# A change to a kernel

A Trainium2 kernel in raw Bass. Each change is traced through the code before it is run; then its result is given, and at the end why.

## The inputs

From the reference program:

~~~python
D_MODEL = 1024
BATCH = 1
SEQ = 512
DEPTH = 1
HEAD_DIM = 64
N_HEADS_SB = 8
N_HEADS_FOX = 8
D_SB = N_HEADS_SB * HEAD_DIM
D_FOX = N_HEADS_FOX * HEAD_DIM
D_MIX = D_SB + D_FOX
D_IN = 3 * D_SB + 3 * D_FOX + N_HEADS_FOX
D_FF = 2816
D_PLE = 256
BLOCK_Q = 128
EPS = 1e-6
FFN_RES_WEIGHT = 0.5
FORGET_BIAS_INIT = 3.0
kernel_name = "hybrid_stickbreak_fox_macaron_block"
_drawn_inputs = setup_inputs
def setup_inputs(seed: int = 0) -> dict:
    key = jax.random.key(seed)
    ks = iter(jax.random.split(key, 32))
    def dense(shape, fan_in):
        return jax.random.normal(next(ks), (DEPTH,) + shape, jnp.float32) * (fan_in ** -0.5)
    def gain(dim):
        return 1.0 + 0.02 * jax.random.normal(next(ks), (DEPTH, dim), jnp.float32)
    inp = {}
    inp["x"] = jax.random.normal(next(ks), (BATCH, SEQ, D_MODEL), jnp.float32)
    inp["p"] = jax.random.normal(next(ks), (DEPTH, BATCH, SEQ, D_PLE), jnp.float32)
    inp["ffn1_pre_g"] = gain(D_MODEL)
    inp["ffn1_w_gate"] = dense((D_MODEL, D_FF), D_MODEL)
    inp["ffn1_w_up"] = dense((D_MODEL, D_FF), D_MODEL)
    inp["ffn1_w_down"] = dense((D_FF, D_MODEL), D_FF)
    inp["ffn1_post_g"] = gain(D_MODEL)
    inp["mix_pre_g"] = gain(D_MODEL)
    inp["w_in"] = dense((D_MODEL, D_IN), D_MODEL)
    inp["b_forget"] = FORGET_BIAS_INIT + 0.5 * jax.random.normal(next(ks), (DEPTH, N_HEADS_FOX), jnp.float32)
    inp["sb_group_g"] = gain(D_SB)
    inp["fox_group_g"] = gain(D_FOX)
    inp["w_out"] = dense((D_MIX, D_MODEL), D_MIX)
    inp["mix_post_g"] = gain(D_MODEL)
    inp["ffn2_pre_g"] = gain(D_MODEL)
    inp["ffn2_w_gate"] = dense((D_MODEL, D_FF), D_MODEL)
    inp["ffn2_w_up"] = dense((D_MODEL, D_FF), D_MODEL)
    inp["ffn2_w_down"] = dense((D_FF, D_MODEL), D_FF)
    inp["ffn2_post_g"] = gain(D_MODEL)
    inp["ple_pre_g"] = gain(D_MODEL)
    inp["w_ple_gate"] = dense((D_MODEL, D_MODEL), D_MODEL)
    inp["w_ple_proj"] = dense((D_PLE, D_MODEL), D_PLE)
    inp["ple_post_g"] = gain(D_MODEL)
    return inp
def setup_inputs(seed=0):
    import zlib
    import numpy as np
    out = dict(_drawn_inputs(seed))
    spreads = {}
    factors = {'ffn1_pre_g': 3.938,
     'ffn1_post_g': 5.565,
     'mix_pre_g': 3.333,
     'sb_group_g': 23.919,
     'fox_group_g': 24.442,
     'mix_post_g': 12.32,
     'ffn2_pre_g': 24.019,
     'ffn2_post_g': 37.685,
     'ple_pre_g': 33.9,
     'ple_post_g': 24.111}
    for name, (base, spread) in spreads.items():
        noise = np.random.default_rng([zlib.crc32(name.encode()), seed]).standard_normal(out[name].shape)
        drawn = base * np.exp(spread * noise) if base else spread * noise
        out[name] = __import__('jax').numpy.asarray(drawn.astype(out[name].dtype))
    for name, factor in factors.items():
        out[name] = (out[name] * factor).astype(out[name].dtype)
    return out
~~~

## The kernel

This version passes the check below. Parts that the changes do not touch are left out, as marked.

~~~python
import concourse.bass as bass
from concourse import mybir
from contextlib import ExitStack
P = 128
SEQ = 512
D = 1024
DC = D // P
FF = 2816
FC = FF // P
HEADS = 8
HD = 64
TILES = HEADS // 2
# ... lines 13 to 16 left out
GAINS = [("ffn1_pre_g", 8), ("ffn1_post_g", 8), ("mix_pre_g", 8), ("sb_group_g", 4), ("fox_group_g", 4),
         ("mix_post_g", 8), ("ffn2_pre_g", 8), ("ffn2_post_g", 8), ("ple_pre_g", 8)]
GAIN_AT = {}
GAIN_ROWS = 0
for _name, _rows in GAINS:
    GAIN_AT[_name] = GAIN_ROWS
    GAIN_ROWS += _rows
SLOTS = 4
STEP_UNITS = 8
STEPS = FC // 2
UP_UNITS = STEPS * STEP_UNITS
DOWN_UNITS = 2 * FC
TILE_UNITS = 12
PARTS = DC
PAIR_UNITS = 3
OUT_UNITS = PARTS + PAIR_UNITS * (DC // 2)
EARLY = 6
XIN_BANK = [4, 5, 6, 7] * 2
TAIL_STEPS = 2
BODY_STEPS = STEPS - TAIL_STEPS
TAIL_UNITS = 4 * TAIL_STEPS
PLE_UNITS = 20
U_UP = [0, UP_UNITS + DOWN_UNITS + TILES * TILE_UNITS + OUT_UNITS]
U_DOWN = [u + UP_UNITS for u in U_UP]
U_MIX = U_DOWN[0] + DOWN_UNITS
U_OUT = U_MIX + TILES * TILE_UNITS
U_PAIR = U_OUT + PARTS
PAIR_ORDER = [(0, 0), (1, 0), (0, 1), (0, 2), (1, 1), (1, 2), (2, 0), (2, 1), (2, 2), (3, 0), (3, 1), (3, 2)]
# ... lines 45 to 51 stand in the diff
Z_COLS = sum(Z_W)
PART_BANKS = [[(4,), (7, 4), (4,)], [(7,), (4, 0), (1,)]]
PART_AT = [[(0,), (1, 2), (3,)], [(4,), (5, 6), (7,)]]
PART_ROW = [2, 3, 4, 5, 6, 7, 0, 1]
EVICTED = PARTS - 2
T_PART = [2, 5]
BANK4_FREE = {2: 1, 3: 3, 5: 4}
L_AT = {3: (0, 0, 512), 2: (1, 0, 384), 0: (1, 384, 128), 1: (2, 0, 256)}
PROJ_BANK = [5, 6, 7, 4] * 2
GATE_BANK = [5, 6, 7, 4] * 2
XT_BANK = [1, 2, 3, 0] * 2
LAST_COLS = [slice(0, 256), slice(256, 512)]
LAST_BANK = 5
HALVES = [slice(0, 256), slice(256, 512)]
N_FFN1_PRE, N_FFN1_POST, N_MIX_PRE, N_SB, N_FOX, N_MIX_POST, N_FFN2_PRE, N_FFN2_POST, N_PLE_PRE = range(9)
SQ_AT = [0, 8, 17, 25, 29, 33, 42, 50, 59, 67]
ADD_AT = [0, 7, 12, 19, 23, 27, 32, 39, 44, 51]
SUM_AT = [0, 1, 3, 4, 5, 6, 8, 9, 11, 12]
HALVED = [N_FFN1_POST, N_MIX_POST, N_FFN2_POST]
ORDER = [range(8), [4, 5, 6, 7, 0, 1, 2, 3], range(8), range(8)]
FIRST_THREE = [(0, 0), (0, 1), (1, 0)]
SECOND_AHEAD = [(), (), (0,), (1, 2), (3,), (4,), (5, 6), (7,)]
def pair_unit(i, n):
    return U_PAIR + PAIR_ORDER.index((i, n))
def x_at(stage, k):
    return 9 * stage + k + 1
def build(nc, t, out):
    f32, f32r = mybir.dt.float32, mybir.dt.float32r
    ALU, ACT, AX = mybir.AluOpType, mybir.ActivationFunctionType, mybir.AxisListType.X
    MUL, ADD, SUB, MAX, MIN = ALU.mult, ALU.add, ALU.subtract, ALU.max, ALU.min
    def ds(start, size):
        return bass.ds(start, size)
    with ExitStack() as ctx:
        def sb(name, shape, dt=f32):
            return ctx.enter_context(nc.sbuf_tensor(name, shape, dt))
        def sem(name):
            return ctx.enter_context(nc.semaphore(name))
# ... lines 89 to 98 left out
        rms = sb("rms", [P, 2, SEQ])
# ... lines 100 to 117 left out
        o_sq = rms[:, 1, :]
# ... lines 119 to 137 left out
        hold = scratch[:, 0:3072].rearrange("p (c n) -> p c n", n=SEQ)
        el = scratch[:, 3072:4352]
        spf = scratch[:, 4352:5632]
        pr = scratch[:, 5632:6912]
        wf_raw = scratch[:, 6656:6720].rearrange("p (k n) -> p k n", n=HEADS)
        gains_in = scratch[0:GAIN_ROWS, 1536:1536 + P]
        const_in = scratch[:, 0:5 * P].rearrange("p (i n) -> p i n", n=P)
        scan_ones = rms[0:HEADS, 1, :]
        fz, fa, fl = (sq[0:HEADS, 0, :], sq[0:HEADS, 1, :], pr[0:HEADS, 0:SEQ])
        bank = [ctx.enter_context(nc.psum_tensor(f"bank{i}", [P, SEQ], f32)) for i in range(8)]
        Z, O_BANK, G_BANK, L_BANKS, T_BANK = bank[0:3], bank[3], bank[4], [bank[5], bank[6]], bank[7]
        PT_BANKS = [L_BANKS[1], L_BANKS[0], T_BANK]
        gains_loaded, b_loaded, wf_loaded, p_loaded = map(sem, ("gains_loaded", "b_loaded", "wf_loaded", "p_loaded"))
        first_gains_loaded = sem("first_gains_loaded")
        x_loaded = [sem(f"x_loaded{i}") for i in range(4)]
        raw_loaded = [sem(f"raw_loaded{i}") for i in range(SLOTS)]
        raw_loaded_2nd = [sem(f"raw_loaded_2nd{i}") for i in range(SLOTS)]
        w_hi, w_lo, w_used = sem("w_hi"), sem("w_lo"), sem("w_used")
        zeroed, consts, const_hi = sem("zeroed"), sem("consts"), sem("const_hi")
        gains_t, gains_ready, x_t = sem("gains_t"), sem("gains_ready"), sem("x_t")
        x_ready, xg_hi, xg_lo = sem("x_ready"), sem("xg_hi"), sem("xg_lo")
        squared, acc_zero, added, summed, ln_done, rms_ready = map(sem, (
            "squared", "acc_zero", "added", "summed", "ln_done", "rms_ready"))
        gate_out, up_out, silu_done, h_f, h_hi_s, h_lo_s = map(sem, (
            "gate_out", "up_out", "silu_done", "h_full", "h_hi", "h_lo"))
        y_done, y_copied, y_scaled = sem("y_done"), sem("y_copied"), sem("y_scaled")
# ... lines 164 to 169 stand in the diff
        z_done, absz, exp_z, lnz, sp_full, sp_hi, sp_lo, tri_done, a_exp, a_hi, a_lo = map(sem, (
            "z_done", "absz", "exp_z", "lnz", "sp_full", "sp_hi", "sp_lo", "tri_done", "a_exp", "a_hi", "a_lo"))
        l_done, neg_max, p_exp, rcp, p_scaled, pt_done, pt_hi, pt_lo = map(sem, (
            "l_done", "neg_max", "p_exp", "rcp", "p_scaled", "pt_done", "pt_hi", "pt_lo"))
        o_done, o_added, o_hi, o_out = sem("o_done"), sem("o_added"), sem("o_hi"), sem("o_out")
        o_half, k_doubled = sem("o_half"), sem("k_doubled")
        fx_doubled = [sem(f"fx_doubled{hh}") for hh in range(2)]
        part_hi, part_lo = sem("part_hi"), sem("part_lo")
        fox_done, y_half, y_out = sem("fox_done"), sem("y_half"), sem("y_out")
        p_t, p_copied, p_hi, p_lo = sem("p_t"), sem("p_copied"), sem("p_hi"), sem("p_lo")
        ple_loaded = [sem(f"ple_loaded{i}") for i in range(2)]
        ple_hi, ple_lo, g_post_loaded = sem("ple_hi"), sem("ple_lo"), sem("g_post_loaded")
        post_part = sem("post_part")
        e_done, e_copied, gate_done, sig_done, e_out, e_squared, eg_out = map(sem, (
            "e_done", "e_copied", "gate_done", "sig_done", "e_out", "e_squared", "eg_out"))
        pre_ln, pre_ready, post_sum, post_ln, post_ready = map(sem, (
            "pre_ln", "pre_ready", "post_sum", "post_ln", "post_ready"))
        xt_done, out_ready = sem("xt_done"), sem("out_ready")
        out_stored = [sem(f"out_stored{i}") for i in range(4)]
        block = ctx.enter_context(nc.Block())
        @block.sync
        def _(sp):
            def load_gains(names, loaded):
                for name, rows in names:
                    sp.dma_start(gains_in[GAIN_AT[name]:GAIN_AT[name] + rows, :],
# ... lines 195 to 202 left out
            def load_unit(u, slot, src, k, size=4 * P):
# ... lines 204 to 206 left out
                sp.dma_start(dst, src).then_inc(raw_loaded[slot], 16)
# ... lines 208 to 240 left out
            def load_ple(i, slot, src):
                if not isinstance(i, int) or i >= 2:
                    sp.wait_ge(ple_lo, i - 1)
                sp.dma_start(ple_raw[slot].unsqueeze(1), src).then_inc(ple_loaded[slot], 16)
# ... lines 245 to 291 left out
            def double_fx(tile):
# ... lines 293 to 295 left out
                for hh in range(2):
                    hd = 2 * tile + hh
                    sp.wait_ge(qk_hi, 8 * tile + 2 * hh + 6)
                    first = HD * (1 - hh)
                    sp.dma_start(plain(kf_twice[hh][others[hh], :]), plain(kf_twice[hh][halves[hh], :])).then_inc(fx_doubled[hh], 16)
                    sp.dma_start(plain(q_aug[hh][halves[hh], :]), plain(qf_both[hh][halves[hh], :])).then_inc(fx_doubled[hh], 16)
                    sp.dma_start(plain(q_aug[hh][first:first + 2, :]), plain(f4[hd:hd + 33:32, :])).then_inc(fx_doubled[hh], 16)
                    sp.dma_start(plain(k_aug[hh][first + 32:first + 34, :]),
                                 plain(f4[64 + hd:64 + hd + 33:32, :])).then_inc(fx_doubled[hh], 16)
            for tile in range(1, TILES):
                for j in range(TILE_UNITS):
# ... lines 307 to 311 left out
                    load_unit(U_MIX + TILE_UNITS * tile + j, j % SLOTS,
                              w_in[:, 4 * kh:4 * kh + 4, 512 * c + tile * P:512 * c + tile * P + P], 4)
            w_out = t["w_out"][0].rearrange("(k p) n -> p k n", p=P)
            for r in range(PARTS):
                if r == 5:
                    double_k(TILES - 1)
                    double_fx(TILES - 1)
                row = PART_ROW[r]
                load_unit(U_OUT + r, r % SLOTS, w_out[:, 0:TILES - 1, P * row:P * (row + 1)], TILES - 1, (TILES - 1) * P)
            for i, n in PAIR_ORDER:
                u = pair_unit(i, n)
                c = slice(2 * P * i, 2 * P * (i + 1))
                if n == 0:
                    load_unit(u, u % SLOTS, w_out[:, TILES - 1:TILES, c], 1, 2 * P)
                else:
                    load_unit(u, u % SLOTS, w_out[:, TILES + 2 * n - 2:TILES + 2 * n, c], 2)
# ... lines 328 to 344 left out
        def _(pool):
# ... lines 346 to 369 left out
            for hh in range(2):
                first = HD * (1 - hh)
                low, high = (slice(first + 32 * i, first + 32 * i + 32) for i in range(2))
# ... lines 373 to 383 left out
        def w_slot(p, slot, first, size=P):
            return w_r[:, p, slot, first:first + size]
# ... lines 386 to 388 left out
        def _(act):
            def split_hi(u, slot, after=None):
                if after is not None:
                    act.wait_ge(w_used, after)
                if isinstance(u, int):
                    act.wait_ge(raw_loaded[slot], 16 * (u // SLOTS + 1))
                    if U_MIX <= u < U_MIX + TILE_UNITS:
# ... lines 396 to 407 left out
            def squares(n, k, src, c=slice(0, SEQ)):
                if k >= 2:
                    act.wait_ge(added, ADD_AT[n] + max(1, k - 2))
                act.activation(sq[:, k % 2, c], src, ACT.Square).then_inc(squared, 1)
            def factor(n, slot, s_bank, count, half=0, c=slice(0, SEQ)):
                act.wait_ge(summed, SUM_AT[n] + half + 1)
                act.activation(rms[:, slot, c], s_bank[:, c], ACT.Ln, bias=eps_col[:, :], scale=1.0 / count).then_inc(ln_done, 1)
                act.wait_ge(ln_done, SUM_AT[n] + half + 1)
                act.activation(rms[:, slot, c], rms[:, slot, c], ACT.Exp, scale=-0.5).then_inc(rms_ready, 1)
# ... lines 417 to 419 left out
            def prep(stage, n, gain, used, between=None):
# ... lines 421 to 423 left out
                for i, k in enumerate(ORDER[stage]):
                    for h, c in enumerate(HALVES if i == 0 else (slice(0, SEQ),)):
                        act.wait_ge(x_ready, 9 * stage + h if i == 0 else x_at(stage, i))
                        act.activation(xg[:, 0, k, c], xT[:, k, c], ACT.Copy, scale=gains[:, g + k:g + k + 1]).then_inc(xg_hi, 1)
# ... lines 428 to 430 left out
            def up(f, pre_bank):
                n = N_FFN1_PRE if f == 0 else N_FFN2_PRE
                def step(s, first=False, p_copy=False):
                    for j in range(EARLY if first else 0, STEP_UNITS):
# ... lines 435 to 439 left out
                        if first and j == 6:
# ... lines 441 to 451 left out
                if f == 0:
                    step(0, first=True)
# ... lines 454 to 475 left out
            def down(f):
# ... lines 477 to 497 left out
                for j in range(4):
                    ahead(base, 0, 4, j)
                for m in range(4):
                    if m == 3:
                        act.wait_ge(w_used, base + 4)
                    else:
                        act.wait_ge(y_done, 6 * f + m + 1)
                    squares(n, m, bank[m + 4][:, :])
                for j in range(4, 7):
                    ahead(base, 0, 4, j)
                if f == 1:
                    for i in range(2):
                        split_ple(PLE_UNITS - 2 + i, i, base + 6)
                for m in range(4, 8):
                    if m == 7:
                        act.wait_ge(w_used, base + 8)
                        for h, c in enumerate(HALVES):
                            squares(n, 7, bank[3][:, c], c)
                    else:
                        act.wait_ge(y_done, 6 * f + m)
                        squares(n, m, bank[m - 4][:, :])
                ahead(base, 0, 4, 7)
                if f == 1:
                    act.wait_ge(w_lo, UNITS)
                    e_copy(0)
                    e_copy(1)
# ... lines 524 to 530 stand in the diff
                    act.activation(k[hh][halves[hh], :], hold[halves[hh], cq + 1, :], ACT.Copy).then_inc(qk_hi, 1)
            def v_split(tile, kind):
                act.wait_ge(v_t, 2 * tile + kind + 1)
                act.activation(v_r[kind][:, :, :, 0, :], v_source(kind), ACT.Copy).then_inc(v_hi, 1)
            def softplus(hd):
                for b in range(3):
                    e = el[:, 512 * b:512 * b + Z_W[b]]
                    act.wait_ge(z_done, 3 * hd + b + 1)
                    act.activation(e, Z[b][:, 0:Z_W[b]], ACT.Abs).then_inc(absz, 1)
                    act.wait_ge(absz, 3 * hd + b + 1)
                    act.activation(e, e, ACT.Exp, scale=-1.0).then_inc(exp_z, 1)
                    act.wait_ge(exp_z, 3 * hd + b + 1)
                    act.activation(e, e, ACT.Ln, bias=1.0).then_inc(lnz, 1)
                for b in range(3):
                    c = slice(512 * b, 512 * b + Z_W[b])
                    act.wait_ge(sp_full, 3 * hd + b + 1)
                    act.activation(sp_r[0][:, c], spf[:, c], ACT.Copy).then_inc(sp_hi, 1)
            def mixer_start():
                for j in range(EARLY, 9):
                    ahead(U_MIX, 0, TILE_UNITS, j)
                    if j == 7:
                        factor(N_MIX_PRE, 0, bank[2], D)
                    if j == EARLY:
                        act.wait_ge(wf_zero, 1)
                        act.wait_ge(wf_loaded, 16)
                        act.activation(wf_part[0], wf_raw, ACT.Copy).then_inc(wf_hi, 1)
# ... lines 557 to 562 left out
                act.activation(fa, fa, ACT.Exp, scale=-1.0).then_inc(f_act, 1)
                act.wait_ge(f_act, 2)
                act.activation(fa, fa, ACT.Ln, bias=1.0).then_inc(f_act, 1)
                ahead(U_MIX, 0, TILE_UNITS, 9)
# ... lines 567 to 570 left out
                act.activation(f4[64:64 + HEADS, :], plain(f4[0:HEADS, :]), ACT.Copy, scale=-1.0).then_inc(f_act, 1)
                act.wait_ge(f_step, 5)
                act.activation(f4[96:96 + HEADS, :], plain(f4[32:32 + HEADS, :]), ACT.Copy, scale=-1.0).then_inc(f_act, 1)
                softplus(0)
                ahead(U_MIX, 0, TILE_UNITS, 10)
                ahead(U_MIX, 0, TILE_UNITS, 11)
            def mixer_tile(j, more):
                for hh in range(2):
                    hd = 2 * j + hh
                    def unit(x):
                        if more:
                            ahead(U_MIX + TILE_UNITS, j, TILE_UNITS, 6 * hh + x)
# ... lines 583 to 588 left out
                    def softmax_exp(i, b):
                        lb, at, w = L_AT[b]
                        src = L_BANKS[lb % 2][:, at:at + w]
                        first = 512 * lb + at
                        act.wait_ge(neg_max, 4 * hd + (1, 3, 3, 4)[i])
                        act.activation(pr[:, first:first + w], src, ACT.Exp, bias=stat[:, 0, b:b + 1],
# ... lines 595 to 624 left out
                    def out_hi(kind, gain):
                        if hh == 0:
                            return
                        act.wait_ge(o_added, 2 * hd + kind + 2)
                        g = gains[:, ds(GAIN_AT[gain] + j, 1)]
                        act.activation(oT[0][:, ds(j + 4 * kind, 1), :], o_sum[:, kind, :].unsqueeze(1), ACT.Copy,
                                       scale=g).then_inc(o_hi, 1)
# ... lines 632 to 661 left out
            def first_hi(k):
                g = GAIN_AT["ffn1_pre_g"]
                act.wait_ge(x_t, k + 1)
                act.activation(xg[:, 0, k, :], bank[XIN_BANK[k]][:, :], ACT.Copy, scale=gains[:, g + k:g + k + 1]).then_inc(xg_hi, 1)
# ... lines 666 to 691 left out
            prep(1, N_MIX_PRE, "mix_pre_g", U_DOWN[0], early(U_MIX, TILE_UNITS))
            mixer_start()
            with act.Fori(0, TILES - 1) as j:
                mixer_tile(j, True)
            mixer_tile(TILES - 1, False)
# ... lines 697 to 725 left out
            act.activation(cols[:, 0, :], bank[0][:, 0:TB], ACT.Ln, bias=eps_col[:, :], scale=1.0 / D).then_inc(pre_ln, 1)
            act.wait_ge(pre_ln, 1)
            act.activation(cols[:, 0, :], cols[:, 0, :], ACT.Exp, scale=-0.5).then_inc(pre_ready, 1)
# ... lines 729 to 733 left out
            for b in range(TB):
                last = b == TB - 1
                def sigmoid(r, c=slice(0, SEQ), done=0):
# ... lines 737 to 739 left out
                    act.activation(sig[r % 4][:, c], gate_bank(r, c)[:, c], ACT.Sigmoid,
                                   scale=cols[:, 0, b:b + 1]).then_inc(sig_done, 1)
# ... lines 742 to 760 left out
                act.activation(cols[:, 3, b:b + 1], cols[:, 3, b:b + 1], ACT.Ln, bias=eps_col[:, :], scale=1.0 / D).then_inc(post_ln, 1)
                act.wait_ge(post_ln, b + 1)
                act.activation(cols[:, 3, b:b + 1], cols[:, 3, b:b + 1], ACT.Exp, scale=-0.5).then_inc(post_ready, 1)
        @block.vector
        def _(dve):
# ... lines 766 to 795 left out
            def low(stage, i, gain):
                g = GAIN_AT[gain]
                k = ORDER[stage][i]
                for h, c in enumerate(HALVES if i == 0 else (slice(0, SEQ),)):
                    dve.wait_ge(xg_hi, 9 * stage + h if i == 0 else x_at(stage, i))
                    dve.scalar_tensor_tensor(xg[:, 1, k, c], xT[:, k, c], gains[:, g + k:g + k + 1],
                                             plain(xg[:, 0, k, c]), MUL, SUB).then_inc(xg_lo, 1)
            def into_x(stage, n, gain, source, pre_gain, between=None):
                g = GAIN_AT[gain]
                def update(i, at, c=slice(0, SEQ)):
                    m = ORDER[stage][i]
                    tmp = gu[2 + i % 2][:, c]
                    dve.scalar_tensor_tensor(tmp, source(m)[:, c], gains[:, g + m:g + m + 1], rms[:, 0, c], MUL, MUL)\
# ... lines 809 to 831 left out
            def up(f):
                n = N_FFN1_PRE if f == 0 else N_FFN2_PRE
                def step(s, st, units=range(0, STEP_UNITS), first=False):
# ... lines 835 to 837 left out
                    if first:
# ... lines 839 to 841 left out
                    if first and f == 1:
# ... lines 843 to 845 left out
                    for a in range(2):
                        dve.tensor_tensor(gu[a], banks[a][:, :], rms[:, 0, :], MUL).then_inc(gate_out, 1)
                    for a in range(2):
                        dve.tensor_tensor(gu[2 + a], banks[2 + a][:, :], rms[:, 0, :], MUL).then_inc(up_out, 1)
                    for a in range(2):
# ... lines 851 to 853 left out
                        dve.tensor_tensor(gu[2 + a], gu[a], gu[2 + a], MUL).then_inc(h_f, 1)
# ... lines 855 to 859 left out
                if f == 0:
                    step(0, 0, range(EARLY, STEP_UNITS), first=True)
                    step(1, 1)
                else:
                    step(0, 0, range(8, 12), first=True)
# ... lines 865 to 874 left out
            def down(f):
# ... lines 876 to 880 left out
                    for c in range(2):
                        dve.wait_ge(p_hi, c + 1)
                        dve.tensor_tensor(pT_r[1][:, c, :], pT[c], plain(pT_r[0][:, c, :]), SUB).then_inc(p_lo, 1)
                with dve.Fori(1, BODY_STEPS) as s:
                    if f == 1:
                        for i in range(2):
                            ple_lo_row(2 * s - 2 + i, i)
                    for j in range(4):
                        ahead(U_DOWN[f], s, 4, j)
                if f == 1:
                    for i in range(2):
                        ple_lo_row(2 * BODY_STEPS - 2 + i, i)
                for j in range(4):
                    ahead(base, 0, 4, j)
                for m in range(4):
                    add(n, m)
                    if m == 0:
                        dve.wait_ge(squared, SQ_AT[n] + 1)
                    dve.tensor_copy(y_low[:, m, :], bank[m + 4][:, :]).then_inc(y_copied, 1)
                for j in range(4, 7):
                    ahead(base, 0, 4, j)
                if f == 1:
                    for i in range(2):
                        ple_lo_row(PLE_UNITS - 2 + i, i)
                for m in range(4, 6):
# ... lines 906 to 914 stand in the diff
                    dve.wait_ge(qk_hi, 8 * tile + (4 * kind + 2 * hh + 1))
                    dve.tensor_tensor(q[hh][others[hh], :], hold[halves[hh], cq, :], plain(q[hh][halves[hh], :]),
                                      SUB).then_inc(qk_lo, 1)
                    dve.wait_ge(qk_hi, 8 * tile + (4 * kind + 2 * hh + 2))
                    dve.tensor_tensor(low[hh][halves[hh], :], hold[halves[hh], cq + 1, :], plain(k[hh][halves[hh], :]),
                                      SUB).then_inc(qk_lo, 1)
            def v_split(tile, kind):
                dve.wait_ge(v_hi, 2 * tile + kind + 1)
                dve.tensor_tensor(v_r[kind][:, :, :, 1, :], v_source(kind), plain(v_r[kind][:, :, :, 0, :]),
                                  SUB).then_inc(v_lo, 1)
            def softplus(hd, b):
                c = slice(512 * b, 512 * b + Z_W[b])
                dve.wait_ge(lnz, 3 * hd + b + 1)
                dve.scalar_tensor_tensor(spf[:, c], Z[b][:, 0:Z_W[b]], 0.0, el[:, c], MAX, ADD).then_inc(sp_full, 1)
            def softplus_lo(hd):
                for b in range(3):
                    c = slice(512 * b, 512 * b + Z_W[b])
                    dve.wait_ge(sp_hi, 3 * hd + b + 1)
                    dve.tensor_tensor(sp_r[1][:, c], spf[:, c], plain(sp_r[0][:, c]), SUB).then_inc(sp_lo, 1)
            def mixer_start():
                for j in range(EARLY, 9):
                    ahead(U_MIX, 0, TILE_UNITS, j)
                    if j == EARLY:
                        dve.wait_ge(wf_hi, 1)
                        dve.tensor_tensor(wf_part[1], wf_raw, plain(wf_part[0]), SUB).then_inc(wf_lo, 1)
                dve.memset(scan_ones, 1.0).then_inc(f_step, 1)
                dve.wait_ge(rms_ready, SUM_AT[N_MIX_PRE] + 1)
                dve.memset(acc[:, 0, :], 0.0).then_inc(acc_zero, 1)
                dve.memset(acc[:, 1, :], 0.0).then_inc(acc_zero, 1)
# ... lines 944 to 950 stand in the diff
                dve.wait_ge(f_half, 1)
                dve.tensor_tensor(fz, bank[3][0:HEADS, :], fl, ADD).then_inc(f_half, 1)
                dve.wait_ge(f_half, 2)
                dve.tensor_tensor(fz, fz, rms[0:HEADS, 0, :], MUL).then_inc(f4_ready, 1)
                qk_split(0, 0)
                hold_pair(0)
                dve.wait_ge(f4_ready, 1)
                dve.wait_ge(f_act, 3)
                dve.tensor_scalar(fz, fz, b_col[:, :], 0.0, ADD, MIN).then_inc(f_step, 1)
                dve.wait_ge(f_step, 2)
                dve.tensor_tensor(fz, fz, fa, SUB).then_inc(f_step, 1)
                dve.wait_ge(f_step, 3)
                dve.tensor_tensor_scan(fl, scan_ones, fz, 0.0, MUL, ADD).then_inc(f_step, 1)
                ahead(U_MIX, 0, TILE_UNITS, 9)
                dve.wait_ge(f_act, 4)
                dve.wait_ge(f_step, 4)
                dve.tensor_tensor(f4[32:32 + HEADS, :], fl, plain(f4[0:HEADS, :]), SUB).then_inc(f_step, 1)
                qk_split(0, 1)
                hold_pair(1)
                for b in range(3):
                    softplus(0, b)
                softplus_lo(0)
                ahead(U_MIX, 0, TILE_UNITS, 10)
                ahead(U_MIX, 0, TILE_UNITS, 11)
            def mixer_tile(j, more):
                for hh in range(2):
                    hd = 2 * j + hh
                    def unit(x):
                        if more:
                            ahead(U_MIX + TILE_UNITS, j, TILE_UNITS, 6 * hh + x)
# ... lines 981 to 987 left out
                    def project_out(g):
                        if more:
                            dve.wait_ge(w_used, U_MIX + TILE_UNITS + 6 * hh + 2 * g + 2 + TILE_UNITS * j)
                            hold_tile_column(3 * hh + g, G_BANK[:, :])
# ... lines 992 to 1000 left out
                    def normalise(i, b):
# ... lines 1002 to 1006 left out
                        dve.tensor_scalar(pr[:, c], pr[:, c], stat[:, 2, b:b + 1], None, MUL).then_inc(p_scaled, 1)
# ... lines 1008 to 1034 left out
                    def out_sum(kind):
                        dve.wait_ge(o_half, 2 * hd + kind + 1)
                        dve.tensor_tensor(o_sum[halves[hh], kind, :], O_BANK[halves[1], :], o_sum[halves[hh], kind, :],
                                          ADD).then_inc(o_added, 1)
                    def out_lo(kind, gain):
# ... lines 1040 to 1042 left out
                        dve.scalar_tensor_tensor(oT[1][:, ds(j + 4 * kind, 1), :].squeeze(1), o_sum[:, kind, :],
                                                 gains[:, ds(GAIN_AT[gain] + j, 1)],
                                                 plain(oT[0][:, ds(j + 4 * kind, 1), :].squeeze(1)), MUL, SUB).then_inc(o_out, 1)
# ... lines 1046 to 1074 left out
            first = GAINS[0][1]
            dve.wait_ge(gains_t, 1)
            dve.tensor_copy(gains[:, 0:first], bank[7][:, 0:first]).then_inc(gains_ready, 1)
            def first_lo(k):
                g = GAIN_AT["ffn1_pre_g"]
                dve.wait_ge(xg_hi, k + 1)
                dve.scalar_tensor_tensor(xg[:, 1, k, :], bank[XIN_BANK[k]][:, :], gains[:, g + k:g + k + 1],
                                         plain(xg[:, 0, k, :]), MUL, SUB).then_inc(xg_lo, 1)
# ... lines 1083 to 1100 left out
            dve.tensor_copy(gains[:, first:GAIN_ROWS], bank[4][:, first:GAIN_ROWS]).then_inc(gains_ready, 1)
            dve.wait_ge(gains_ready, 2)
            for name in ("ffn1_post_g", "ffn2_post_g"):
                post = gains[:, GAIN_AT[name]:GAIN_AT[name] + DC]
                dve.tensor_scalar(post, post, 0.5, None, MUL).then_inc(gains_ready, 1)
            up(0)
            down(0)
            into_x(1, N_FFN1_POST, "ffn1_post_g", lambda m: y_low[:, m, :] if m < 4 else bank[m - 4][:, :],
                   "mix_pre_g", early(U_MIX, TILE_UNITS))
            mixer_start()
            dve.sem_inc(o_added, 1)
            with dve.Fori(0, TILES - 1) as j:
                mixer_tile(j, True)
            mixer_tile(TILES - 1, False)
            for i in range(DC // 2):
                base = U_PAIR + PAIR_UNITS * i
                banks = bank[4 * (i % 2):4 * (i % 2) + 4]
                def out_half(half, a, c=slice(0, SEQ)):
                    dve.tensor_tensor(gu[2 * a + half][:, c], banks[2 * half + a][:, c], rms[:, half, c], MUL).then_inc(y_half, 1)
# ... lines 1120 to 1156 left out
            for b in range(TB):
                last = b == TB - 1
                def gated(r, c=slice(0, SEQ), done=0):
                    half = r % 2
                    dve.wait_ge(sig_done, r + 1 + done)
                    dve.tensor_tensor(e_tok[TB * half + b][:, c], e_tok[TB * half + b][:, c], sig[r % 4][:, c],
                                      MUL).then_inc(e_out, 1)
                    dve.wait_ge(e_out, r + 1 + done)
                def gained(r, c=slice(0, SEQ)):
                    half = r % 2
                    dve.tensor_tensor(sig[r % 4][:, c], e_tok[TB * half + b][:, c],
                                      g_post[:, 512 * half + c.start:512 * half + c.stop], MUL).then_inc(eg_out, 1)
                def finish(r, c=slice(0, SEQ)):
                    dve.scalar_tensor_tensor(sig[r % 4][:, c], sig[r % 4][:, c], cols[:, 3, b:b + 1], bank[XT_BANK[r]][:, c],
                                             MUL, ADD).then_inc(out_ready, 1)
                gated(2 * b)
                gained(2 * b)
                if last:
                    r = 2 * b + 1
                    for i, c in enumerate(LAST_COLS):
                        gated(r, c, i)
                        e = e_tok[TB + b][:, c]
                        dve.scalar_tensor_tensor(sq[:, 1, c], e, 1.0, e, MUL, MUL, accum_out=stat[:, 0, i:i + 1])\
# ... lines 1180 to 1202 left out
        def _(pe):
# ... lines 1204 to 1244 left out
            def up(f, stage):
                n = N_FFN1_PRE if f == 0 else N_FFN2_PRE
                def step(s, st, number):
                    for q in range(4):
                        for kind in range(2):
# ... lines 1250 to 1257 left out
                            for kk in range(2):
                                k = 2 * q + kk
# ... lines 1260 to 1264 left out
                                for a in range(2):
                                    last = blocks(bank[4 * st + 2 * kind + a][:, :], j % SLOTS, 256 * kk + P * a,
# ... lines 1267 to 1287 left out
                def first_steps():
                    for q in range(4):
                        chunks = [(kk, i) for kk in range(2) for i in range(3)] if q == 0 else \
                            [(kk, i) for i in range(3) for kk in range(2)]
                        for kk, i in chunks:
                            u, k = 3 * q + i, 2 * q + kk
                            s, kind = FIRST_THREE[i]
                            pe.wait_ge(w_lo, U_UP[1] + u + 1)
                            if q == 0 and kk == 0 and i == 0:
# ... lines 1297 to 1299 left out
                            for a in range(2):
                                last = blocks(bank[4 * s + 2 * kind + a][:, :], u % SLOTS, 256 * kk + P * a,
                                              xg[:, 0, k, :], xg[:, 1, k, :], k == 0, k == DC - 1)
                            if kk == 1:
                                last.then_inc(w_used, 1)
                            if u == 10 and kk == 1:
                                sum_rows(n, bank[7])
                    for q in range(4):
# ... lines 1308 to 1311 left out
                        for kk in range(2):
                            k = 2 * q + kk
                            for a in range(2):
                                last = blocks(bank[6 + a][:, :], u % SLOTS, 256 * kk + P * a,
# ... lines 1316 to 1369 left out
                                   w_ple[0][:, 2 * half + k, :], w_ple[1][:, 2 * half + k, :], k == 0, k == 1)
                last.then_inc(e_done, 1)
            def mixer_start():
                started = set()
                pe.wait_ge(y_copied, 4)
                def mix(j, kk):
                    kp, cp = MIX_FIRST[j]
                    k = 2 * kp + kk
                    i = ORDER[1].index(k)
                    pe.wait_ge(w_lo, U_MIX + j + 1)
                    if j == 0 and kk == 0:
                        started.update(MIX_PAIRS[0])
                        first_blocks(1, [bank[MIX_BANK[c]][:, :] for c in MIX_PAIRS[0]], U_MIX % SLOTS, [0, P])
                        return
                    pe.wait_ge(xg_lo, x_at(1, i))
                    for cc in range(2):
                        c = MIX_PAIRS[cp][cc]
                        if c not in started:
                            started.add(c)
                            if MIX_BANK[c] in (4, 7):
                                pe.wait_ge(ln_done, SUM_AT[N_FFN1_POST] + 2)
                            if MIX_BANK[c] < 4:
                                pe.wait_ge(x_ready, x_at(1, MIX_BANK[c]))
                        last = blocks(bank[MIX_BANK[c]][:, :], (U_MIX + j) % SLOTS, 256 * kk + P * cc,
                                      xg[:, 0, k, :], xg[:, 1, k, :], i == 0, i == DC - 1)
# ... lines 1395 to 1403 stand in the diff
                        sum_rows(N_MIX_PRE, bank[2])
                    if j == 8:
                        pe.wait_ge(xg_lo, x_at(1, DC - 1))
                        pe.wait_ge(wf_lo, 1)
                        for k in range(DC):
                            for part in range(2):
                                last = pe.matmul(bank[3][:, :], wf_cols[:, k, :], xg[:, part, k, :], start=k == 0 and part == 0,
                                                 stop=k == DC - 1 and part == 1, skip_group_check=True)
                        last.then_inc(f_done, 1)
                first_scores(0, 0)
                pe.wait_ge(f4_ready, 1)
            def first_scores(tile, hh):
                pe.wait_ge(k_doubled, 32 * tile + 32)
                pe.wait_ge(qk_lo, 8 * tile + 2 + 2 * hh)
                pe.wait_ge(a_exp, 6 * tile + 3 * hh + 1)
                for b in range(3):
                    for c in Z_BANKS[b]:
                        _, at, w = Z_AT[c]
                        dst = Z[b][:, at:at + w]
                        for k in (k_twice, k_low):
                            pe.matmul(dst, k[hh][:, c * P:(c + 1) * P], q_both[hh][:, c * P:SEQ],
                                      start=at == 0 and k is k_twice, stop=False, skip_group_check=True)
                        last = pe.matmul(Z[b][:, at:at + P], ident_r, mask_sb, start=False, stop=True, skip_group_check=True)
                    last.then_inc(z_done, 1)
            def v_transpose(kind):
                c, b = ((2, T_BANK), (5, O_BANK))[kind]
                for s in range(TB):
                    last = pe.transpose(b[:, s * P:(s + 1) * P], hold[:, c, s * P:(s + 1) * P], ident[:, :])
                last.then_inc(v_t, 1)
            def mixer_tile(j, more):
                for hh in range(2):
                    hd = 2 * j + hh
                    def project(g, halves=(0, 1)):
                        if not more:
                            return
                        for kh in halves:
# ... lines 1440 to 1446 stand in the diff
                                              k == 0, k == DC - 1)
                            last.then_inc(w_used, 1)
                    def parts(x):
                        if more:
                            return
                        for r, b in zip(PART_AT[hh][x], PART_BANKS[hh][x]):
                            pe.wait_ge(w_lo, U_OUT + r + 1)
                            if b == 7:
                                pe.wait_ge(v_lo, 2 * TILES)
# ... lines 1456 to 1462 stand in the diff
                            for k in range(TILES - 1):
                                last = blocks(bank[b][:, :], (U_OUT + r) % SLOTS, P * k, oT[0][:, k, :], oT[1][:, k, :],
                                              k == 0, k == TILES - 2)
                            last.then_inc(w_used, 1)
                    def logits(b):
                        lb, at, w = L_AT[b]
                        lbank = L_BANKS[lb % 2]
                        dst = lbank[:, at:at + w]
                        pe.matmul(dst, qf_both[hh][:, b * P:(b + 1) * P], kf_twice[hh][:, 0:w], start=at == 0, stop=False,
                                  skip_group_check=True)
                        pe.matmul(dst, q_aug[hh][:, b * P:(b + 1) * P], k_aug[hh][:, 0:w], start=False, stop=False,
                                  skip_group_check=True)
                        return pe.matmul(lbank[:, at + b * P:at + (b + 1) * P], ident_r, mask_fx, start=False, stop=True,
                                         skip_group_check=True)
                    def first_logits():
                        pe.wait_ge(qk_lo, 8 * j + 6 + 2 * hh)
                        pe.wait_ge(fx_doubled[hh], 64 * j + 64)
# ... lines 1480 to 1499 stand in the diff
                        for jc in range(c, TB):
                            jb, jat, jw = Z_AT[jc]
                            off = at + (jc - c) * P
                            lhs = tri_r if jc == c else full_r
                            for part in range(2):
                                last = pe.matmul(Z[b][:, off:off + jw], lhs, sp_r[part][:, 512 * jb + jat:512 * jb + jat + jw],
                                                 start=False, stop=(jc == TB - 1 and part == 1), skip_group_check=True)
                    last.then_inc(tri_done, 1)
                    pe.wait_ge(p_exp, 4 * hd + 1)
                    logits(1).then_inc(l_done, 1)
                    project(1)
                    parts(1)
                    def weigh(kind, a):
                        for c in range(TB):
                            b, at, w = Z_AT[c]
                            first = 512 * b + at
                            v = v_cols[kind][:, (2 * c + hh) * P:(2 * c + hh + 1) * P]
                            for part in range(2):
                                last = pe.matmul(O_BANK[:, c * P:SEQ], v, a[part][:, first:first + w], start=c == 0 and part == 0,
                                                 stop=c == TB - 1 and part == 1, skip_group_check=True)
                        last.then_inc(o_done, 1)
                    pe.wait_ge(a_lo, 3 * hd + 3)
                    pe.wait_ge(o_added, 2 * hd + 1)
                    if hh == 0:
                        pe.wait_ge(v_lo, 2 * j + 2)
                    weigh(0, sp_r)
                    pe.wait_ge(p_scaled, 4 * hd + 4)
                    for b in range(3):
# ... lines 1528 to 1530 left out
                        for c in Z_BANKS[b]:
                            _, at, w = Z_AT[c]
                            for q in range(c, TB):
                                lb, lat, _ = L_AT[q]
                                first = 512 * lb + lat + c * P
                                last = pe.transpose(tbank[:, at + (q - c) * P:at + (q - c + 1) * P],
                                                    pr[:, first:first + P], ident[:, :])
# ... lines 1538 to 1543 left out
                    pe.wait_ge(o_added, 2 * hd + 2)
# ... lines 1545 to 1560 left out
            with pe.Fori(0, TILES - 1) as j:
                mixer_tile(j, True)
            mixer_tile(TILES - 1, False)
            def first_halves(i):
                banks = bank[4 * (i % 2):4 * (i % 2) + 4]
                u = pair_unit(i, 0)
                if i == 0:
                    pe.wait_ge(o_out, 2 * TILES - 1)
# ... lines 1569 to 1571 left out
                for a in range(2):
# ... lines 1573 to 1577 left out
                    last = blocks(banks[a][:, :], u % SLOTS, P * a, oT[0][:, TILES - 1, :], oT[1][:, TILES - 1, :],
                                  False, True)
                last.then_inc(w_used, 1)
            def second_halves(i):
                banks = bank[4 * (i % 2):4 * (i % 2) + 4]
                if i == 0:
                    pe.wait_ge(o_out, 2 * TILES)
                if i == 1:
                    pe.wait_ge(ln_done, SUM_AT[N_FOX] + 1)
                for q in range(2):
                    u = pair_unit(i, 1 + q)
                    pe.wait_ge(w_lo, u + 1)
                    for a, kk in ((0, 0), (0, 1), (1, 0), (1, 1)):
                        k = 2 * q + kk
                        last = blocks(banks[2 + a][:, :], u % SLOTS, 2 * P * kk + P * a,
                                      oT[0][:, TILES + k, :], oT[1][:, TILES + k, :], k == 0, k == TILES - 1)
                        if a == 0 and k == TILES - 1:
# ... lines 1595 to 1669 left out
~~~

## The check

Each version is built for the chip and then run in the instruction-level simulator with its race detector on. The run must end, and the outputs must be finite and agree with the reference within bounds. A version can fail by a data race, a semaphore race, a deadlock, NaN or inf, wrong values, a read of memory that it has not written, or a refusal by the build. The simulator fills memory that was never written with NaN and refuses most reads of bytes that still belong to an earlier tile.

## Change 1, to the kernel above

~~~diff
--- before.py
+++ after.py
@@ -45,7 +45,7 @@
 UNITS = U_DOWN[1] + DOWN_UNITS
 MIX_PAIRS = [(3, 4), (2, 5), (0, 1)]
 MIX_FIRST = [(2, 0), (2, 1), (2, 2), (3, 0), (3, 1), (3, 2), (0, 2), (0, 1), (1, 2), (0, 0), (1, 0), (1, 1)]
-MIX_BANK = [0, 1, 7, 5, 6, 4]
+MIX_BANK = [0, 1, 7, 4, 6, 5]
 Z_AT = {0: (0, 0, 512), 1: (1, 0, 384), 3: (1, 384, 128), 2: (2, 0, 256)}
 Z_BANKS = [[0], [1, 3], [2]]
 Z_W = [512, 512, 256]
@@ -164,6 +164,7 @@
         pad_zero = sem("pad_zero")
         wf_zero, wf_hi, wf_lo, f_done, f_step, f_act, f4_ready = map(sem, (
             "wf_zero", "wf_hi", "wf_lo", "f_done", "f_step", "f_act", "f4_ready"))
+        first_v = sem("first_v")
         f_half, last_two = sem("f_half"), sem("last_two")
         hold_ready, qk_hi, qk_lo, v_t, v_hi, v_lo = map(sem, (
             "hold_ready", "qk_hi", "qk_lo", "v_t", "v_hi", "v_lo"))
@@ -524,7 +525,7 @@
                 factor_halves(n, (bank[4], bank[7]))
             def qk_split(tile, kind):
                 first = isinstance(tile, int) and tile == 0
-                act.wait_ge(hold_ready, (2, 4)[kind] if first else 6 * tile + 3 * kind + 2)
+                act.wait_ge(hold_ready, (2, 4)[kind] if first else 6 * tile + 3 * kind)
                 q, k, cq = ((q_both, k_twice, 0), (qf_both, kf_twice, 3))[kind]
                 for hh in range(2):
                     act.activation(q[hh][halves[hh], :], hold[halves[hh], cq, :], ACT.Copy).then_inc(qk_hi, 1)
@@ -906,9 +907,9 @@
                     add(n, m)
                 add_last_two(n)
                 ahead(base, 0, 4, 7)
-            def hold_tile_column(c, src):
+            def hold_tile_column(c, src, held=hold_ready):
                 scale = HD ** -0.5 if c in (0, 3) else 1.0
-                dve.scalar_tensor_tensor(hold[:, c, :], src, scale, rms[:, 0, :], MUL, MUL).then_inc(hold_ready, 1)
+                dve.scalar_tensor_tensor(hold[:, c, :], src, scale, rms[:, 0, :], MUL, MUL).then_inc(held, 1)
             def qk_split(tile, kind):
                 q, k, low, cq = ((q_both, k_twice, k_low, 0), (qf_both, kf_twice, k_aug, 3))[kind]
                 for hh in range(2):
@@ -944,7 +945,7 @@
                 def hold_pair(cp):
                     dve.wait_ge(w_used, U_MIX + MIX_FIRST.index((ORDER[1][-1] // 2, cp)) + 1)
                     for c in MIX_PAIRS[cp]:
-                        hold_tile_column(c, bank[MIX_BANK[c]][:, :])
+                        hold_tile_column(c, bank[MIX_BANK[c]][:, :], first_v if c in (2, 5) else hold_ready)
                 hold_pair(2)
                 dve.wait_ge(f_done, 1)
                 dve.tensor_copy(fl, bank[3][32:32 + HEADS, :]).then_inc(f_half, 1)
@@ -1395,9 +1396,9 @@
                     if kk == 1:
                         last.then_inc(w_used, 1)
                 for kk in range(2):
-                    mix(0, kk)
-                    mix(1, kk)
-                for j in range(2, TILE_UNITS):
+                    for j in range(3):
+                        mix(j, kk)
+                for j in range(3, TILE_UNITS):
                     mix(j, 0)
                     mix(j, 1)
                     if j == 7:
@@ -1440,7 +1441,7 @@
                             x = 6 * hh + 2 * g + kh
                             pe.wait_ge(w_lo, U_MIX + TILE_UNITS + x + 1 + TILE_UNITS * j)
                             if kh == 0:
-                                pe.wait_ge(hold_ready, 6 + 3 * hh + g + 6 * j)
+                                pe.wait_ge(hold_ready, 4 + 3 * hh + g + 6 * j)
                             for kk in range(4):
                                 k = 4 * kh + kk
                                 last = blocks(G_BANK[:, :], x % SLOTS, P * kk, xg[:, 0, k, :], xg[:, 1, k, :],
@@ -1456,7 +1457,7 @@
                             if b == 0:
                                 pe.wait_ge(a_exp, 3 * hd + 2)
                             if r == 0:
-                                pe.wait_ge(hold_ready, 6 * TILES)
+                                pe.wait_ge(hold_ready, 6 * TILES - 2)
                                 pe.wait_ge(o_out, 2 * TILES - 3)
                             if r in BANK4_FREE:
                                 pe.wait_ge(part_lo, BANK4_FREE[r])
@@ -1480,20 +1481,18 @@
                         logits(3).then_inc(l_done, 1)
                         logits(2)
                         logits(0).then_inc(l_done, 1)
-                    def transposes():
-                        if hh == 0:
-                            pe.wait_ge(hold_ready, 6 * j + 6)
-                            pe.wait_ge(o_added, 2 * hd + 1)
-                            v_transpose(0)
-                            v_transpose(1)
                     if not more:
                         first_logits()
-                        transposes()
                     project(0)
                     parts(0)
                     if more:
                         first_logits()
-                        transposes()
+                    if hh == 0:
+                        pe.wait_ge(hold_ready, 6 * j + 4)
+                        pe.wait_ge(first_v, 2)
+                        pe.wait_ge(o_added, 2 * hd + 1)
+                        v_transpose(0)
+                        v_transpose(1)
                     pe.wait_ge(sp_lo, 3 * hd + 3)
                     for c in range(TB):
                         b, at, w = Z_AT[c]
~~~

### Trace

1. The hunks in order.
- `MIX_BANK`: column 3 moves from bank 5 to bank 4, and column 5 from bank 4 to bank 5.
- New semaphore `first_v`.
- ACT `qk_split` waits on `hold_ready` for `6 * tile + 3 * kind` in tiles after the first.
- `hold_tile_column` takes the semaphore to raise.
- `hold_pair` raises `first_v` for columns 2 and 5 and `hold_ready` for the others.
- PE `mixer_start` runs units 0, 1 and 2 with kk = 0, then with kk = 1.
- `project` waits for 4 in place of 6, and `parts` for `6 * TILES - 2`.
- The transposes follow `parts(0)` and `first_logits` in every tile and also wait for `first_v` >= 2.

2. Do the new `hold_ready` counts match? In tile 0, `hold_pair(2)` raises 1 and 2 for columns 0 and 1. `hold_pair(0)` raises 3 and 4 for columns 3 and 4. `hold_pair(1)` raises `first_v` to 2. In tile t >= 1, column c brings the count to 6t + c - 1. Kind 0 needs column 1, which is 6t. Kind 1 needs column 4, which is 6t + 3. Both equal the new ACT waits. The last tile ends at 4 + 18 = 22 = `6 * TILES - 2`. The transposes of tile j need column 5, which is 6j + 4, as written. In tile 0 the value 4 says nothing of columns 2 and 5, and `pe.wait_ge(first_v, 2)` covers them. The counts agree.

3. Can the new unit order stall? With kk = 0 the queue now runs `mix(0,0)`, `mix(1,0)`, `mix(2,0)`. The last starts banks 0 and 1 and waits for `x_ready` of `x_at(1, 0)` = 10 and `x_at(1, 1)` = 11. The first `w_used` of this phase comes from `mix(0, 1)`, which always needed `xg_lo` 11, and that low part follows `x_ready` 11. So the first release needs no later x chunk than before. The increments still come as units 0, 1, 2 at kk = 1. The accumulation begins at `i == 0` in each bank. Nothing printed closes a cycle here.

4. Is bank 4 free when column 3 starts it? `first_blocks` now writes banks 4 and 6 in the branch that returns before the `ln_done` wait. `factor_halves(n, (bank[4], bank[7]))` names bank 4 first, and by `factor` each half's Exp follows its own Ln. The first half of x needs the first half of rms, hence that Ln's read of bank 4. The body of `first_blocks` is left out, but its operands are the xg chunk derived from that x. Bank 4's older y data is copied by `y_copied` >= 4. Bank 7 keeps its own wait for the second Ln. This looks ordered, subject to the unprinted body.

5. Is G_BANK (bank 4) free at the first `project(0)`? It held column 3, read at `hold_ready` 3, and the wait is for 4 + 0 + 0 + 0 = 4. The read is complete. For g = 1 the wait is 5, the previous projected column. That swap is what allows the smaller number.

6. Who now reads bank 5, and who next writes it? `L_BANKS` is `[bank[5], bank[6]]`. Column 5 sits in bank 5 and is read by DVE in `hold_pair(1)`. The next writer is PE: `logits(3)` with `L_AT[3]` = (0, 0, 512) writes all of bank 5 with start true. Its waits are `pe.wait_ge(qk_lo, 8 * j + 6 + 2 * hh)`, which is 6 in tile 0, and `fx_doubled[0]` >= 64.

7. Does `qk_lo` >= 6 imply the read? DVE order is `qk_split(0, 0)` giving 1 to 4, `hold_pair(0)`, the forget steps, `ahead(..., 9)`, `qk_split(0, 1)` giving 5 to 8, then `hold_pair(1)`. The sixth increment is the second instruction of `qk_split(0, 1)`. Two more subtractions and column 2 stand between it and the read of column 5. The wait does not cover it. Earlier, column 3 lived in bank 5 and was read in `hold_pair(0)`, which the same wait did cover.

8. Does `fx_doubled[0]` imply it? The SP copies wait for `qk_hi` >= 6, an ACT copy of held columns 3 and 4, and move f4 rows that are complete by ACT's `f_act` after `f_step` 5. Those precede `hold_pair(1)` on DVE. Lines 293 to 295 are left out; the printed waits name nothing later, and nothing raised by column 5 other than `first_v` is a direct signal.

9. Does `project(0)`, queued before the first logits, supply the order? Its `hold_ready` wait is 4, reached in `hold_pair(0)`. The old wait of 6 did cover `hold_pair(1)`, and this was lost. Its `w_lo` waits are for units 12 and 13 of the mixer. The body of `ahead` is not printed. `hold_pair(1)` needs `w_used` of unit 11 while only calls up to 9 stand before it, so a call for j splits a later unit. With four slots and `down` making calls 4 to 7 over its last four units, that is most naturally j + 4. Unit 13 is then call 9, before `qk_split(0, 1)`. Only if the distance were 3 would call 10, after the softplus, give an order. The natural reading gives none.

10. Does an earlier PE wait help? `first_scores` waits for `qk_lo` 2, `k_doubled` and an `a_exp` count of 1; `f4_ready` is 1 before `qk_split(0, 0)`. PE having issued the unit-11 matmuls orders DVE behind PE, not the reverse. `first_v` is waited for only after `first_logits()` in the queue.

11. So PE may write logits into bank 5 while DVE reads, or has yet to read, column 5. The Trainium skill's PSUM page says a TensorE write and a VectorE read in one bank and quadrant at once is a collision, and that the hardware does not arbitrate. If the write came first, the fox values of tile 0 would be lost too.

12. Remaining places. `v_transpose(0)` writes bank 7 after `first_v` 2, so column 2 has been read. Bank 3 was read before `f4_ready`. In the last tile, with `hh == 0`, `parts(0)` uses bank 4, away from banks 7 and 3, and `parts(1)` with bank 7 still follows the transposes. The positions of the weight splits against `v_split` in that tile are left out; with `more` the same `project(0)` precedes the transposes, so a stall there is less likely.

13. Weighing: the counts are consistent, and the deadlock suspicions are weak. The missing order on bank 5 in tile 0, `logits(3)` against `hold_pair(1)`, is the fault met first, and a race detector should report it whatever the timing. Forecast: a data race. The doubt is the unseen `ahead` distance.

Verdict before the run: it fails with a data race (chance of passing: 12 in 100).

### Result

The version failed with a data race.

~~~text
PsumBankConflict: PSUM bank conflict (core 0): PE WRITE(bank5) and the earlier DVE READ(bank5) both use PSUM bank 5, partitions 0-31, and nothing orders them: the earlier instruction is DVE instruction #323 and engine PE is only synchronized with DVE instructions through #319.
Prior Instruction I-2643 : DVE TensorScalarPtr out=[dt.float32@scratch_set+2560:[[6912, 128], [1, 512]]] in=[dt.float32@bank5_set:[[512, 128], [1, 512]], 1, dt.float32@rms_set:[[1024, 128], [1, 512]]] op0=AluOpType.mult reverse0=False op1=AluOpType.mult reverse1=False apply_transpose=False is_tensor_scalar_addr=False is_scalar_tensor_tensor=True is_tensor_tensor_scan=False negate_second_output=False  update:S[first_v]++1
Current Instruction I-5081 :  PE Matmult wait:S[fx_doubled0]>=R[PE_tmp_5078] out=[dt.float32@bank5_set:[[512, 128], [1, 512]]] in=[dt.float32r@big_set+8192:[[22528, 128], [1, 512]], dt.float32r@big_set+5504:[[22528, 128], [1, 128]]] start_tensor_calc=True stop_tensor_calc=False tile_size=(128, 128) tile_position=(0, 0) 
~~~

## Trying a fix

Step 7 found it: the bank5 write, I-5081, is `logits(3)`. The unordered read, I-2643 (DVE #323, raising `first_v`), holds column 5. PE's knowledge ends at #319. `first_logits` needs the `first_v` wait itself; both tile paths run it before the transposes, so moving the wait covers both.

~~~diff
--- before.py
+++ after.py
@@ -1477,4 +1477,5 @@
                                          skip_group_check=True)
                     def first_logits():
+                        pe.wait_ge(first_v, 2)
                         pe.wait_ge(qk_lo, 8 * j + 6 + 2 * hh)
                         pe.wait_ge(fx_doubled[hh], 64 * j + 64)
@@ -1490,5 +1491,4 @@
                     if hh == 0:
                         pe.wait_ge(hold_ready, 6 * j + 4)
-                        pe.wait_ge(first_v, 2)
                         pe.wait_ge(o_added, 2 * hd + 1)
                         v_transpose(0)
~~~

`first_v` reaches 2 only after both reads in `hold_pair(1)`, so bank 5 is free before `logits(3)`, and the transposes still follow that wait. DVE reaches `hold_pair(1)` without needing a logit or a projected column, and the original waited for the same reads before `project(0)`, so a deadlock is unlikely. The early bank 4 start in `first_blocks` and the last tile's later transposes rest partly on left-out lines, which is the remaining risk. Chance of passing: 85 in 100.

The patched version passed the check.

The run confirms that waiting for `first_v` >= 2 in `first_logits` orders column 5's read ahead of the logits in bank 5; the patched version was not run on a chip. The patch cures the fault and keeps the early `project(0)`. In tile 0 it gives up starting the logits before `hold_pair(1)` has read its banks; in the second half of that tile and in later tiles the wait is already met. Dropping the later wait was not tested alone.

## Why change 1 failed

The rule is in the message ("nothing orders them") and on the Trainium skill's PSUM page: TensorE and VectorE in one bank and quadrant at once collide without arbitration.

In the passing kernel bank 5 held column 3, read in `hold_pair(0)` before `qk_lo` 5. Column 5 lay in bank 4, guarded by the `project(0)` wait of 6, which the change lowered to 4. A chip could be harmed by that collision or by an early overwrite of column 5 (not run).

The trace in hindsight. Step 7 decided it: `qk_lo` 6 leaves two subtractions and column 2 before the read of column 5. Step 9 guessed the distance of `ahead`, whose body is left out, and its "only" is too narrow: at a distance of 2, call 11 would split unit 13 and give an order too. The result settles that nothing on that path ordered PE behind that read. Step 8 lacked the start of `double_fx`; the result shows that `fx_doubled[0]` gives no such order either. Step 4 rested on the unprinted `first_blocks`. Neither bank 4 nor a stall was reported in the failing run, and the patched version passed the same check without further edits there.

To carry over. When a column moves to another PSUM bank, list that bank's next writer and check that its waits cover the new column's read; a semaphore count that covered the old occupant may be reached earlier than the new read.
